# A change to a kernel

A Trainium2 kernel in Tile for eight cores. Each change is traced through the code before it is run; then its result is given, and at the end why.

## The inputs

From the reference program:

~~~python
D_MODEL = 2048
BATCH = 1
SEQ = 256
DEPTH = 1
D_MIX = D_MODEL
D_RG = D_MIX // 2
D_S5 = D_MIX - D_RG
RG_HEADS = 16
RG_HEAD_DIM = D_RG // RG_HEADS
RG_CONV_W = 4
RG_C = 8.0
S5_GROUP = 16
S5_GROUPS = D_S5 // S5_GROUP
S5_STATE = 64
DT_MIN = 1e-3
DT_MAX = 1e-1
D_FF = 3 * D_MODEL
FFN_CONV_W = 3
EPS = 1e-6
D_IN = 2 * D_RG + D_S5
kernel_name = "hymba_style_rglru_s5_convffn_block"
_first_inputs = setup_float32
_narrow_inputs = setup_float32
~~~

The reference program's inputs, by name, type and shape, before any split over the cores:

~~~text
x: bfloat16 [1, 256, 2048]
norm1_g: bfloat16 [1, 2048]
w_in: bfloat16 [1, 2048, 3072]
rg_conv_w: bfloat16 [1, 4, 1024]
rg_conv_b: bfloat16 [1, 1024]
rg_wa: bfloat16 [1, 16, 64, 64]
rg_ba: bfloat16 [1, 1024]
rg_wi: bfloat16 [1, 16, 64, 64]
rg_bi: bfloat16 [1, 1024]
rg_lambda: bfloat16 [1, 1024]
s5_log_dt: bfloat16 [1, 64]
s5_a_re: bfloat16 [1, 64, 64]
s5_a_im: bfloat16 [1, 64, 64]
s5_b_re: bfloat16 [1, 64, 64, 16]
s5_b_im: bfloat16 [1, 64, 64, 16]
s5_c_re: bfloat16 [1, 64, 16, 64]
s5_c_im: bfloat16 [1, 64, 16, 64]
s5_d: bfloat16 [1, 1024]
s5_w_glu: bfloat16 [1, 1024, 1024]
s5_b_glu: bfloat16 [1, 1024]
out_norm_rg_g: bfloat16 [1, 1024]
out_norm_s5_g: bfloat16 [1, 1024]
w_out: bfloat16 [1, 2048, 2048]
norm2_g: bfloat16 [1, 2048]
ffn_w_up: bfloat16 [1, 2048, 12288]
ffn_conv_w: bfloat16 [1, 3, 12288]
ffn_conv_b: bfloat16 [1, 12288]
ffn_w_down: bfloat16 [1, 6144, 2048]
final_norm_g: bfloat16 [2048]
~~~

## The kernel

This version passes the check below.

~~~python
import math
from contextlib import ExitStack
import concourse.bass as bass
import concourse.tile as tile
from concourse import mybir
ALL = ("core_a", "core_b", "hbm")
F32 = mybir.dt.float32
BF = mybir.dt.bfloat16
I32 = mybir.dt.int32
ACT = mybir.ActivationFunctionType
ALU = mybir.AluOpType
AX = mybir.AxisListType
L = 4
NC_ = 256 // L
T = 256
EPS = 1e-6
GROUPS = [list(range(8))]
def input_shard_spec():
    return {
        "rg_conv_w": (None, None, ALL),
        "rg_conv_b": (None, ALL),
        "rg_wa": (None, ALL, None, None),
        "rg_ba": (None, ALL),
        "rg_wi": (None, ALL, None, None),
        "rg_bi": (None, ALL),
        "rg_lambda": (None, ALL),
        "s5_log_dt": (None, ALL),
        "s5_a_re": (None, ALL, None),
        "s5_a_im": (None, ALL, None),
        "s5_b_re": (None, ALL, None, None),
        "s5_b_im": (None, ALL, None, None),
        "s5_c_re": (None, ALL, None, None),
        "s5_c_im": (None, ALL, None, None),
        "s5_d": (None, ALL),
        "s5_w_glu": (None, None, ALL),
        "s5_b_glu": (None, ALL),
        "w_out": (None, None, ALL),
        "out_norm_rg_g": (None, ALL),
        "out_norm_s5_g": (None, ALL),
        "norm2_g": (None, ALL),
        "ffn_w_down": (None, None, ALL),
        "final_norm_g": (ALL,),
    }
def kernel(tc: tile.TileContext, ins: dict, outs: list) -> None:
    nc = tc.nc
    out = outs[0]
    pid = nc.partition_id()
    V, S, G, PE, SP = nc.vector, nc.scalar, nc.gpsimd, nc.tensor, nc.sync
    def tt(eng, o, a, b, op):
        return eng.tensor_tensor(out=o, in0=a, in1=b, op=op)
    def ts(eng, o, a, s1, s2, op0, op1=None):
        if op1 is None:
            return eng.tensor_scalar(out=o, in0=a, scalar1=s1, scalar2=None, op0=op0)
        return eng.tensor_scalar(out=o, in0=a, scalar1=s1, scalar2=s2, op0=op0, op1=op1)
    def stt(o, a, s, b, op0, op1):
        return V.scalar_tensor_tensor(out=o, in0=a, scalar=s, in1=b, op0=op0, op1=op1)
    es, es2 = ExitStack(), ExitStack()
    with (
        tc.sbuf_pool(name="sb", bufs=1) as sb,
        tc.sbuf_pool(name="wk", bufs=2) as wk,
        tc.sbuf_pool(name="tp2", bufs=6) as tp2,
        tc.sbuf_pool(name="tp1", bufs=9) as tp1,
        tc.psum_pool(name="ps", bufs=8) as ps,
        tc.manual_schedule(),
    ):
        def st(shape, dt, name):
            return sb.tile(shape, dt, name=name)
        def tg_(shape, dt, tag, name):
            return sb.tile(shape, dt, tag=tag, name=name)
        def f2k(shape, name):
            return tp2.tile(shape, F32, tag="f2k", name=name)
        def f1k(name):
            return tp1.tile([128, 256], F32, tag="f1k", name=name)
        def bank():
            return ps.tile([128, 512], F32, tag="s", name="s")
        n1_all = st([128, 9, 2], F32, "n1_all")
        z_all = st([128, 8, 256], BF, "z_all")
        rg_all = st([128, 8, 256], BF, "rg_all")
        s5_all = st([128, 8, 256], BF, "s5_all")
        x1a = st([128, 2, 8, 256], BF, "x1a")
        x1_all = [x1a[:, m] for m in range(2)]
        sq_all = [st([128, 9, n], F32, f"sq_all{n}") for n in (4, 2)]
        first = [t_[:] for t_ in (z_all, rg_all, s5_all, x1a)] + [t_[:, 0:8] for t_ in (n1_all, *sq_all)]
        idf = st([128, 128], F32, "idf")
        G.memset(idf[:], 0.0)
        cc = es.enter_context(tc.collective(replica_groups=GROUPS, shared_outs=first, sems=8))
        sems = list(cc.sems)
        def gather(dst, src):
            sem = sems.pop(0)
            pat = "R p f -> S p R f" if len(src.shape) == 2 else "R p a f -> S p R a f"
            inc = cc.remote_dma_broadcast_einops(dst, src, remote_sem=sem, repeat=pat)
            cc.wait_inc(sem, inc, acquire=[dst])
        G.affine_select(out=idf[:], in_=idf[:], compare_op=ALU.not_equal, fill=1.0, base=0,
                        pattern=[[-1, 128]], channel_multiplier=1)
        idb = st([128, 128], BF, "idb")
        V.tensor_copy(out=idb[:], in_=idf[:])
        onesf = st([128, 128], F32, "onesf")
        V.memset(onesf[:], 1.0)
        hpi = st([128, 1], F32, "hpi")
        V.memset(hpi[:], 1.5707963)
        onesb = st([128, 1], BF, "onesb")
        V.memset(onesb[:], 1.0 / 1024)
        onesh = st([128, 1], BF, "onesh")
        V.memset(onesh[:], 1.0 / 2048)
        mhalf = st([128, 4], F32, "mhalf")
        V.memset(mhalf[:], -0.5)
        wz = st([128, 256], BF, "wz")
        V.memset(wz[:], 0.0)
        def warm(n, rhs=None):
            p_ = bank()
            rhs = wz[:] if rhs is None else rhs
            for _ in range(n):
                PE.matmul(out=p_[:, 0:256], lhsT=wz[:, 0:128], rhs=rhs, start=True, stop=True)
        warm(8)
        X = st([128, L, 2, 4, 2, 16], BF, "X")
        V.memset(X[:], 0.0)
        gw = st([128, 2, 128], BF, "gw")
        V.memset(gw[:], 0.0)
        KT = st([128, L, 128], BF, "KT")
        V.memset(KT[:], 0.0)
        rho = st([128, 4, 2, NC_], F32, "rho")
        V.memset(rho[:], 0.0)
        u_rg = st([128, 260], BF, "u_rg")
        V.memset(u_rg[:, 0:4], 0.0)
        for t_ in (n1_all, *sq_all):
            V.memset(t_[:, 8], EPS)
        H = st([128, 4, 2, NC_ + 2], BF, "H")
        V.memset(H[:, :, :, 0:2], 0.0)
        x_sb = tg_([128, 2, 2048], BF, "xf", "x_sb")
        x_src = ins["x"][0].rearrange("(h p) d -> p h d", p=128)
        one = lambda k: ins[k][0].rearrange("(n c) -> n c", c=128)
        prow0 = st([28, 128], BF, "prow0")
        scr = st([128, 2], F32, "scr")
        b_sb = st([128, 2, 4, 16], BF, "b_sb")
        c_sb = st([128, 2, 64], BF, "c_sb")
        def xload(c):
            SP.dma_start(out=x_sb[:, :, c * 1024:(c + 1) * 1024], in_=x_src[:, :, c * 1024:(c + 1) * 1024])
        xload(0)
        for r0, n, s_ in (
            (0, 4, ins["s5_a_re"][0].rearrange("(i g) p -> i (g p)", g=2)),
            (4, 4, ins["s5_a_im"][0].rearrange("(i g) p -> i (g p)", g=2)),
            (24, 4, ins["s5_log_dt"][0].rearrange("(i g) -> i g", g=2).unsqueeze(2).to_broadcast([4, 2, 64])),
            (8, 16, one("norm1_g")),
        ):
            SP.dma_start(out=prow0[r0:r0 + n, :], in_=s_)
        xload(1)
        def touch(func, k=0):
            S.activation(out=scr[:, k:k + 1], in_=onesf[:, 0:1], func=func)
        touch(ACT.Exp)
        x_own = st([128, 2, 256], BF, "x_own")
        SP.dma_start(out=x_own[:], in_=x_src[:, :, bass.ds(pid * 256, 256)])
        prow1 = st([9, 128], BF, "prow1")
        C1 = {"cw": 0, "cb": 4, "lam": 5, "ba": 6, "bi": 7, "d": 8}
        NM = {"cb": "rg_conv_b", "lam": "rg_lambda", "ba": "rg_ba", "bi": "rg_bi", "d": "s5_d"}
        def row1(*keys):
            for k in keys:
                if k == "cw":
                    SP.dma_start(out=prow1[0:4, :], in_=ins["rg_conv_w"][0])
                else:
                    SP.dma_start(out=prow1[C1[k]:C1[k] + 1, :], in_=one(NM[k]))
        w_in = tg_([128, 16, 3, 128], BF, "wh", "w_in")
        wi_src = ins["w_in"][0].rearrange("(k p) (s c) -> p k s c", p=128, s=3)
        def win(s_, c):
            SP.dma_start(out=w_in[:, c * 8:(c + 1) * 8, s_, :],
                         in_=wi_src[:, c * 8:(c + 1) * 8, s_, bass.ds(pid * 128, 128)])
        def gwl(r, nm):
            for h in range(2):
                SP.dma_start(out=gw[h * 64:(h + 1) * 64, r, h * 64:(h + 1) * 64], in_=ins[nm][0, h])
        for r, nm in enumerate(("re", "im")):
            SP.dma_start(out=b_sb[:, r], in_=ins["s5_b_" + nm][0].rearrange("(i g) p h -> (g p) i h", g=2))
        win(2, 0)
        for r, nm in enumerate(("re", "im")):
            SP.dma_start(out=c_sb[:, r], in_=ins["s5_c_" + nm][0].rearrange("g h p -> (g h) p"))
        row1("cw", "cb", "lam")
        win(2, 1)
        row1("ba", "bi", "d")
        win(0, 0)
        win(0, 1)
        gwl(0, "rg_wa")
        gwl(1, "rg_wi")
        win(1, 0)
        prow2 = st([6, 9, 128], BF, "prow2")
        C2 = {"g2": 48, "bg": 50, "grg": 51, "gs5": 52}
        fw_src = ins["ffn_conv_w"][0].rearrange("k (s c) -> s k c", s=2)
        fb_src = ins["ffn_conv_b"][0].rearrange("(s c) -> s c", s=2)
        for i, k in enumerate(("s5_b_glu", "out_norm_rg_g", "out_norm_s5_g")):
            SP.dma_start(out=prow2[2 + i:3 + i, 8, :], in_=one(k))
        win(1, 1)
        SP.dma_start(out=prow2[0:2, 8, :], in_=one("norm2_g"))
        for s_ in range(2):
            SP.dma_start(out=prow2[:, 3 * s_:3 * s_ + 3, :],
                         in_=fw_src[s_, :, bass.ds(pid * 768, 768)].rearrange("k (n c) -> n k c", c=128))
        w_glu = st([128, 8, 128], BF, "w_glu")
        SP.dma_start(out=w_glu[:], in_=ins["s5_w_glu"][0].rearrange("(k p) c -> p k c", p=128))
        SP.dma_start(out=prow2[:, 6:8, :], in_=fb_src[:, bass.ds(pid * 768, 768)].rearrange("s (n c) -> n s c", c=128))
        w_up = st([128, 16, 2, 768], BF, "w_up")
        wu_src = ins["ffn_w_up"][0].rearrange("(k p) (s c) -> p k s c", p=128, s=2)
        w_dn = st([128, 8, 6, 256], BF, "w_dn")
        wd_src = ins["ffn_w_down"][0].rearrange("(r b p) c -> p r b c", p=128, b=6)
        chunks = [("up", q, c, s_) for q in range(3) for c in range(4) for s_ in range(2)]
        chunks += [("dn", c, 0, 0) for c in range(8)]
        def weights(n, behind=None):
            for i in range(n):
                kind, hf, c, s_ = chunks.pop(0)
                if kind == "up":
                    dst = w_up[:, c * 4:(c + 1) * 4, s_, hf * 256:hf * 256 + 256]
                    mark = w_up[0:1, c * 4, s_, hf * 256:hf * 256 + 2]
                    src = wu_src[:, c * 4:(c + 1) * 4, s_, bass.ds(pid * 768 + hf * 256, 256)]
                else:
                    dst, mark, src = w_dn[:, hf], w_dn[0:1, hf, 0, 0:2], wd_src[:, hf]
                if i == 0 and behind is not None:
                    behind.memset(mark, 0.0)
                SP.dma_start(out=dst, in_=src)
        class Rstd:
            def __init__(self, name):
                self.name = name
            def power(self, ms, eng=None):
                self.rs = st([128, ms.shape[1]], F32, "rs_" + self.name)
                if eng is S:
                    iv_ = st([128, ms.shape[1]], F32, "iv_" + self.name)
                    V.reciprocal(out=iv_[:], in_=ms)
                    S.activation(out=self.rs[:], in_=iv_[:], func=ACT.Sqrt)
                else:
                    tt(G, self.rs[:], ms, mhalf[:, 0:ms.shape[1]], ALU.pow)
            def spread(self, o=0):
                self.ps = bank()
                for h in range(2):
                    PE.matmul(out=self.ps[:, h * 128:(h + 1) * 128],
                              lhsT=self.rs[:, o + h:o + h + 1].to_broadcast([128, 128]), rhs=idf[:],
                              start=True, stop=True)
                return self.ps
            def copy(self, eng=None):
                rb = st([128, 256], F32, "rb_" + self.name)
                if eng is S:
                    S.activation(out=rb[:], in_=self.ps[:, 0:256], func=ACT.Copy)
                else:
                    V.tensor_copy(out=rb[:], in_=self.ps[:, 0:256])
                return rb
        def total(dst, name):
            s2 = st([128, dst.shape[2]], F32, "s2_" + name)
            V.tensor_reduce(out=s2[:], in_=dst[:].rearrange("p r h -> p h r"), axis=AX.X, op=ALU.add)
            return s2[:]
        xT = tg_([128, 16, 256], BF, "xo", "xT")
        def xtr(c):
            xb = bank()
            xtv = xb[:].bitcast(BF).rearrange("p (k t) -> p k t", t=256)
            for k in range(4):
                for h in range(2):
                    PE.transpose(out=xtv[:, k, h * 128:(h + 1) * 128],
                                 in_=x_sb[:, h, (4 * c + k) * 128:(4 * c + k + 1) * 128], identity=idb[:])
            return xtv
        KS = L + 1
        kx = st([128, KS], F32, "kx")
        G.iota(kx[:], pattern=[[1, KS]], base=0, channel_multiplier=0, allow_small_or_imprecise_dtypes=True)
        kc = st([128, NC_], F32, "kc")
        G.iota(kc[:], pattern=[[L, NC_]], base=0, channel_multiplier=0, allow_small_or_imprecise_dtypes=True)
        pi = st([128, 1], I32, "pi")
        G.iota(pi[:], pattern=[[0, 1]], base=0, channel_multiplier=1)
        pj = st([128, 2], I32, "pj")
        ts(V, pj[:, 0:1], pi[:], 4, 1, ALU.arith_shift_right, ALU.bitwise_and)
        msk = st([128, 2], F32, "msk")
        V.tensor_copy(out=msk[:, 1:2], in_=pj[:, 0:1])
        ts(V, msk[:, 0:1], msk[:, 1:2], -1.0, 1.0, ALU.mult, ALU.add)
        p0 = bank()
        p0v = p0[:, 0:14].bitcast(BF)
        PE.transpose(out=p0v, in_=prow0[:], identity=idb[0:28, 0:28])
        xtb = [xtr(0), xtr(1)]
        P0 = st([128, 24], F32, "P0")
        V.tensor_copy(out=P0[:], in_=p0v[:, 0:24])
        are, aim = P0[:, 0:4], P0[:, 4:8]
        dt = st([128, 4], F32, "dt")
        S.activation(out=dt[:], in_=p0v[:, 24:28], func=ACT.Exp)
        a2 = P0[:, 0:8].rearrange("p (r i) -> p r i", r=2)
        ad = st([128, 2, 4], F32, "ad")
        tt(V, ad[:], a2, dt[:].unsqueeze(1).to_broadcast([128, 2, 4]), ALU.mult)
        magt = st([128, 4, KS], F32, "magt")
        tt(V, magt[:], ad[:, 0].unsqueeze(2).to_broadcast([128, 4, KS]),
           kx[:].unsqueeze(1).to_broadcast([128, 4, KS]), ALU.mult)
        mag = st([128, 4, KS], F32, "mag")
        S.activation(out=mag[:], in_=magt[:], func=ACT.Exp)
        MAGIC = 12582912.0
        fr = st([128, 3, 4], F32, "fr")
        stt(fr[:, 0], aim, 1.0 / (2 * math.pi), dt[:], ALU.mult, ALU.mult)
        angs, rnds = st([128, 2, 4, KS], F32, "angs"), st([128, 4, KS], F32, "rnds")
        angc = f2k([128, 2, 4, NC_], "angc")
        rndc = f2k([128, 4, NC_], "rndc")
        def angles(eng, f, kt, n, ang, rnd):
            tt(eng, ang[:, 1], f.unsqueeze(2).to_broadcast([128, 4, n]),
               kt[:].unsqueeze(1).to_broadcast([128, 4, n]), ALU.mult)
            ts(eng, rnd[:], ang[:, 1], MAGIC, -MAGIC, ALU.add, ALU.add)
            if eng is V:
                tt(eng, ang[:, 1], ang[:, 1], rnd[:], ALU.subtract)
        def fold(ang):
            stt(ang[:, 0], ang[:, 1], -1.0, ang[:, 1], ALU.mult, ALU.max)
        def sincos(dst, ang):
            S.activation(out=dst[0], in_=ang[0], func=ACT.Sin, scale=-6.283185, bias=hpi[:])
            S.activation(out=dst[1], in_=ang[1], func=ACT.Sin, scale=6.283185)
        angles(V, fr[:, 0], kx, KS, angs, rnds)
        fold(angs)
        ts(V, fr[:, 1], fr[:, 0], MAGIC, -MAGIC, ALU.add, ALU.add)
        tt(V, fr[:, 2], fr[:, 0], fr[:, 1], ALU.subtract)
        angles(G, fr[:, 2], kc, NC_, angc, rndc)
        css = st([128, 2, 4, KS], F32, "css")
        sincos((css[:, 0], css[:, 1]), (angs[:, 0], angs[:, 1]))
        sm = st([128, 8, 4], F32, "sm")
        tt(V, sm[:, 0:2], a2, a2, ALU.mult)
        tt(V, sm[:, 0], sm[:, 0], sm[:, 1], ALU.add)
        V.reciprocal(out=sm[:, 1], in_=sm[:, 0])
        iv = st([128, 2, 4], F32, "iv")
        tt(V, iv[:], a2, sm[:, 1].unsqueeze(1).to_broadcast([128, 2, 4]), ALU.mult)
        def xt_act(ks):
            for k in ks:
                S.activation(out=xT[:, k, :], in_=xtb[k // 4][:, k % 4], func=ACT.Copy, scale=P0[:, 8 + k:9 + k])
        xtb += [xtr(2), xtr(3)]
        ssq = st([128, 2], F32, "ssq")
        junk = st([128, 256], BF, "junk")
        for h in range(2):
            S.activation(out=junk[:], in_=x_own[:, h], func=ACT.Square, scale=2048 ** -0.5,
                         accum_out=ssq[:, h:h + 1])
        gather(n1_all[:, 0:8], ssq[:])
        tt(G, angc[:, 1], angc[:, 1], rndc[:], ALU.subtract)
        xt_act([4, 5, 6, 7, 0, 1, 2, 3])
        warm(9)
        w_out = tg_([128, 16, 256], BF, "xf", "w_out")
        wo_src = ins["w_out"][0].rearrange("(k p) c -> p k c", p=128)
        for c in range(2):
            SP.dma_start(out=w_out[:, 8 * c:8 * c + 8], in_=wo_src[:, 8 * c:8 * c + 8])
        weights(1)
        Ak = st([128, 2, 4, KS], F32, "Ak")
        tt(V, Ak[:], css[:], mag[:].unsqueeze(1).to_broadcast([128, 2, 4, KS]), ALU.mult)
        ni = Ak[:, 1, :, 1]
        ts(V, sm[:, 2], Ak[:, 0, :, 1], -1.0, None, ALU.add)
        tt(V, sm[:, 4], ni, iv[:, 1], ALU.mult)
        tt(V, sm[:, 5], ni, iv[:, 0], ALU.mult)
        tt(V, sm[:, 3], sm[:, 2], iv[:, 0], ALU.mult)
        tt(V, sm[:, 6], sm[:, 2], iv[:, 1], ALU.mult)
        tt(V, sm[:, 3], sm[:, 3], sm[:, 4], ALU.add)
        tt(V, sm[:, 5], sm[:, 5], sm[:, 6], ALU.subtract)
        sre = sm[:, 3].unsqueeze(1).unsqueeze(3).to_broadcast([128, 2, 4, L])
        sim = sm[:, 5].unsqueeze(1).unsqueeze(3).to_broadcast([128, 2, 4, L])
        wt = st([128, 2, 2, 4, L], F32, "wt")
        w_ = st([128, 2, 4, L], F32, "w_")
        A01 = Ak[:, :, :, 0:L]
        tt(V, wt[:, 0], A01, sre, ALU.mult)
        tt(V, wt[:, 1], A01, sim, ALU.mult)
        tt(V, w_[:, 0], wt[:, 0, 0], wt[:, 1, 1], ALU.subtract)
        tt(V, w_[:, 1], wt[:, 1, 0], wt[:, 0, 1], ALU.add)
        def proj(s_, ks, p_=None, last=False):
            first = p_ is None
            if first:
                p_ = bank()
            for n, k in enumerate(ks):
                PE.matmul(out=p_[:, 0:256], lhsT=w_in[:, k, s_, :], rhs=xT[:, k, :],
                          start=(first and n == 0), stop=(last and n == len(ks) - 1))
            return p_
        cbx = tg_([128, 3072], F32, "ch", "cbx")
        bx = cbx[:, 2048:3072].rearrange("p (a i j c) -> p a i j c", a=4, i=4, j=L)
        cx = cbx[:, 0:2048].rearrange("p (a i j c) -> p a i j c", a=4, i=4, j=L)
        def bc_b(r):
            return b_sb[:, r].unsqueeze(2).to_broadcast([128, 4, L, 16])
        def bc_w(r):
            return w_[:, r].unsqueeze(3).to_broadcast([128, 4, L, 16])
        def x_half(r):
            for h in range(2):
                pr = slice(64 * h, 64 * h + 64)
                tt(V, X[pr, :, r, :, h, :].rearrange("p t i c -> p i t c"), bx[pr, 2 * r], bx[pr, 2 * r + 1],
                   ALU.subtract if r == 0 else ALU.add)
        def x_transposes(r):
            wtp = bank()
            wtv = wtp[:, 0:256].bitcast(BF).rearrange("p (n s) -> p n s", s=128)
            for t_ in range(L):
                PE.transpose(out=wtv[:, t_, :], in_=X[:, t_, r].rearrange("p i g c -> p (i g c)"), identity=idb[:])
            return wtv
        def c1(k, i=0):
            return P1[:, C1[k] + i:C1[k] + i + 1]
        def bc_c(r):
            return CT[:, r].unsqueeze(2).to_broadcast([128, 4, L, 32])
        def bc_a(r):
            return Ak[:, r, :, 1:L + 1].unsqueeze(3).to_broadcast([128, 4, L, 32])
        tt(V, bx[:, 0], bc_b(0), bc_w(0), ALU.mult)
        tt(V, bx[:, 1], bc_b(1), bc_w(1), ALU.mult)
        tt(G, bx[:, 3], bc_b(0), bc_w(1), ALU.mult)
        xc = st([128, 2, 2, 64], BF, "xc")
        for h in range(2):
            ts(G, xc[:, :, h, :], c_sb[:], msk[:, h:h + 1], 0.0, ALU.mult, ALU.add)
        x_half(0)
        tt(V, bx[:, 2], bc_b(1), bc_w(0), ALU.mult)
        n1 = Rstd("n1")
        n1.power(total(n1_all, "n1"))
        x_half(1)
        G.tensor_copy(out=rho[:, :, :, 1:NC_], in_=mag[:, :, L:L + 1].unsqueeze(3).to_broadcast([128, 4, 2, NC_ - 1]))
        tt(V, xT[:, 8:12, :], xtb[2], P0[:, 16:20].unsqueeze(2).to_broadcast([128, 4, 256]), ALU.mult)
        fold(angc)
        WT = st([128, 2 * L, 128], BF, "WT")
        pj5 = None
        for k in range(4, 8):
            pj5 = proj(2, [k], pj5)
            warm(1)
        wtv0 = x_transposes(0)
        ctp = bank()
        ctv = ctp[:, 0:128].bitcast(BF).rearrange("p (r c) -> p r c", r=2)
        for r in range(2):
            PE.transpose(out=ctv[:, r], in_=xc[:, r].rearrange("p h s -> p (h s)"), identity=idb[:])
        CT = st([128, 3, 4, 32], BF, "CT")
        S.activation(out=CT[:, 0:2], in_=ctv.rearrange("p r (i c) -> p r i c", i=4), func=ACT.Copy)
        S.activation(out=CT[:, 2], in_=ctv[:, 1].rearrange("p (i c) -> p i c", i=4), func=ACT.Copy, scale=-1.0)
        V.tensor_copy(out=WT[:, 0:L], in_=wtv0)
        xt_act([12, 13, 14, 15])
        CP = st([128, 2, 4, L, 32], BF, "CP")
        tt(G, cx[:, 0], bc_c(0), bc_a(0), ALU.mult)
        tt(G, cx[:, 1], bc_c(2), bc_a(1), ALU.mult)
        tt(G, CP[:, 0], cx[:, 0], cx[:, 1], ALU.add)
        tt(G, cx[:, 2], bc_c(0), bc_a(1), ALU.mult)
        tt(G, cx[:, 3], bc_c(2), bc_a(0), ALU.mult)
        tt(G, CP[:, 1], cx[:, 3], cx[:, 2], ALU.subtract)
        proj(2, [0, 1, 2, 3], pj5)
        wtv1 = x_transposes(1)
        V.tensor_copy(out=WT[:, L:2 * L], in_=wtv1)
        n1.spread()
        rb1 = n1.copy(S)
        p1 = bank()
        p1v = p1[:, 0:5].bitcast(BF)[:, 0:9]
        PE.transpose(out=p1v, in_=prow1[:], identity=idb[0:9, 0:9])
        proj(2, [8, 9, 10, 11], pj5)
        P1 = st([128, 9], F32, "P1")
        S.activation(out=P1[:], in_=p1v, func=ACT.Copy)
        proj(2, [12, 13, 14, 15], pj5, last=True)
        tcs = st([128, 2, 4, 2, NC_], F32, "tcs")
        sincos((tcs[:, 0], tcs[:, 1]),
               [angc[:, a].unsqueeze(2).to_broadcast([128, 4, 2, NC_]) for a in range(2)])
        tcos, tsin = tcs[:, 0], tcs[:, 1]
        u_s5 = st([128, L, NC_], BF, "u_s5")
        tt(V, u_s5[:].rearrange("p j c -> p c j"), pj5[:, 0:256].rearrange("p (c j) -> p c j", j=L),
           rb1[:].rearrange("p (c j) -> p c j", j=L), ALU.mult)
        dgc = st([128, 5, 128], BF, "dgc")
        for k in range(5):
            S.activation(out=dgc[:, k], in_=idf[:], func=ACT.Copy, scale=c1("cw", k) if k < 4 else c1("d"))
        spm = st([128, 4], F32, "spm")
        S.activation(out=spm[:, 3:4], in_=c1("lam"), func=ACT.Softplus, scale=-1.0)
        touch(ACT.Gelu_apprx_tanh, 1)
        hb = st([128, 4], F32, "hb")
        ts(V, hb[:, 0:2], P1[:, 6:8], 0.5, None, ALU.mult)
        pjr = proj(0, range(3))
        pcos, psin = f2k([128, 4, 2, NC_], "pcos"), f2k([128, 4, 2, NC_], "psin")
        for i in range(4):
            vp = bank()
            for r in range(2):
                for j in range(L):
                    PE.matmul(out=vp[:, r * NC_:(r + 1) * NC_],
                              lhsT=WT[32 * i:32 * i + 32, r * L + L - 1 - j, :],
                              rhs=u_s5[32 * i:32 * i + 32, j, :], start=(j == 0), stop=(j == L - 1),
                              tile_position=(32 * i, 0))
            vv = vp[:, 0:2 * NC_].rearrange("p (r c) -> p r c", r=2)
            tt(V, pcos[:, i], vv, tcos[:, i], ALU.mult)
            tt(V, psin[:, i], vv, tsin[:, i], ALU.mult)
        proj(0, range(3, 16), pjr, last=True)
        vr = f2k([128, 4, 2, NC_], "vr")
        tt(V, vr[:, :, 0], pcos[:, :, 0], psin[:, :, 1], ALU.add)
        tt(V, vr[:, :, 1], pcos[:, :, 1], psin[:, :, 0], ALU.subtract)
        tt(V, u_rg[:, 4:260], pjr[:, 0:256], rb1[:], ALU.mult)
        cp = bank()
        for k in range(4):
            PE.matmul(out=cp[:, 0:256], lhsT=dgc[:, k, :], rhs=u_rg[:, 1 + k:257 + k], start=(k == 0), stop=(k == 3))
        uc = st([128, 256], BF, "uc")
        S.activation(out=uc[:], in_=cp[:, 0:256], func=ACT.Identity, bias=c1("cb"))
        gs = f2k([128, 4, 2, NC_], "gs")
        fl = lambda t_: t_[:].rearrange("p i r c -> p (i r c)")
        V.tensor_tensor_scan(out=fl(gs), data0=fl(rho), data1=fl(vr), initial=0.0, op0=ALU.mult, op1=ALU.add)
        ts(V, spm[:, 0:1], spm[:, 3:4], 2.0, None, ALU.mult)
        kp = bank()
        kpv = kp[:, 0:L * 32].rearrange("p (t c) -> p t c", t=L)
        for i in range(4):
            for t_ in range(L):
                for r in range(2):
                    PE.matmul(out=kpv[32 * i:32 * i + 32, t_, :], lhsT=X[:, t_, r, i].rearrange("p g c -> p (g c)"),
                              rhs=CT[:, 2 * r, i, :], start=(r == 0), stop=(r == 1),
                              skip_group_check=True, tile_position=(0, 32 * i))
        for i in range(4):
            S.activation(out=KT[32 * i:32 * i + 32, :, 32 * i:32 * i + 32], in_=kpv[32 * i:32 * i + 32], func=ACT.Copy)
        gp = bank()
        gp2 = bank()
        PE.matmul(out=gp[:, 0:256], lhsT=gw[:, 0, :], rhs=uc[:], start=True, stop=True)
        PE.matmul(out=gp2[:, 0:256], lhsT=gw[:, 1, :], rhs=uc[:], start=True, stop=True)
        tr, ti = f1k("tr"), f1k("ti")
        S.activation(out=tr[:], in_=gp[:, 0:256], func=ACT.Tanh, scale=0.5, bias=hb[:, 0:1])
        th = f1k("th")
        S.activation(out=th[:], in_=tr[:], func=ACT.Tanh, scale=spm[:, 0:1], bias=spm[:, 0:1])
        S.activation(out=ti[:], in_=gp2[:, 0:256], func=ACT.Tanh, scale=0.5, bias=hb[:, 1:2])
        p2 = bank()
        p2v = p2[:, 0:27].bitcast(BF)
        for a in range(8):
            PE.transpose(out=p2v[:, 6 * a:6 * a + 6], in_=prow2[:, a, :], identity=idb[0:6, 0:6])
        PE.transpose(out=p2v[:, 48:53], in_=prow2[0:5, 8, :], identity=idb[0:5, 0:5])
        xop = bank()
        xov = xop[:, 0:256].bitcast(BF).rearrange("p (m t) -> p m t", m=2)
        for m in range(2):
            for h in range(2):
                PE.transpose(out=xov[:, m, h * 128:(h + 1) * 128], in_=x_own[:, h, m * 128:(m + 1) * 128],
                             identity=idb[:])
        P2 = st([128, 54], F32, "P2")
        c2 = lambda k, i=0: P2[:, C2[k] + i:C2[k] + i + 1]
        hc, hs = st([128, 4, 2, NC_], BF, "hc"), st([128, 4, 2, NC_], BF, "hs")
        tt(V, hc[:], gs[:], tcos, ALU.mult)
        tt(V, hs[:], gs[:], tsin, ALU.mult)
        tt(V, H[:, :, 0, 2:], hc[:, :, 0], hs[:, :, 1], ALU.subtract)
        tt(V, H[:, :, 1, 2:], hc[:, :, 1], hs[:, :, 0], ALU.add)
        V.tensor_copy(out=P2[:, 0:53], in_=p2v[:, 0:53])
        yp = bank()
        yv = yp[:, 0:256].rearrange("p (j c) -> p j c", j=L)
        for t_ in range(L):
            PE.matmul(out=yv[:, t_:L, :], lhsT=KT[:, t_, :], rhs=u_s5[:, 0:L - t_, :],
                      start=(t_ == 0), stop=False, skip_group_check=True)
        PE.matmul(out=yv, lhsT=dgc[:, 4], rhs=u_s5[:], start=False, stop=False, skip_group_check=True)
        for j in range(L):
            for i in range(4):
                for r in range(2):
                    PE.matmul(out=yv[32 * i:32 * i + 32, j, :], lhsT=CP[:, r, i, j, :],
                              rhs=H[:, i, r, 1:NC_ + 1], start=False, stop=(j == L - 1 and r == 1),
                              skip_group_check=True, tile_position=(0, 32 * i))
        pjg = proj(1, range(16), last=True)
        z = st([128, 256], BF, "z")
        S.activation(out=z[:].rearrange("p (c j) -> p j c", j=L), in_=yv, func=ACT.Gelu_apprx_tanh)
        gather(z_all[:], z[:])
        weights(3, G)
        ts(G, hb[:, 2:3], c2("bg"), 0.5, 0.0, ALU.mult, ALU.add)
        ts(G, hb[:, 3:4], c2("gs5"), 0.5, 0.0, ALU.mult, ALU.add)
        zh = f1k("zh")
        ts(G, zh[:], z[:], 0.5, 0.0, ALU.mult, ALU.add)
        zhg = f1k("zhg")
        ts(G, zhg[:], z[:], hb[:, 3:4], 0.0, ALU.mult, ALU.add)
        mu = f1k("mu")
        S.activation(out=mu[:], in_=th[:], func=ACT.Sqrt)
        rc = f1k("rc")
        ts(V, rc[:], th[:], 1.0, None, ALU.add)
        V.reciprocal(out=rc[:], in_=rc[:])
        gi = f1k("gi")
        stt(gi[:], ti[:], 1.0, uc[:], ALU.add, ALU.mult)
        a_ = f1k("a_")
        ts(V, a_[:], rc[:], 2.0, -1.0, ALU.mult, ALU.add)
        tt(V, gi[:], gi[:], rc[:], ALU.mult)
        gate = st([128, 256], F32, "gate")
        tt(V, gate[:], pjg[:, 0:256], rb1[:], ALU.mult)
        gg = f1k("gg")
        S.activation(out=gg[:], in_=gate[:], func=ACT.Gelu_apprx_tanh)
        bb = f1k("bb")
        tt(V, bb[:], mu[:], gi[:], ALU.mult)
        hh = f1k("hh")
        V.tensor_tensor_scan(out=hh[:], data0=a_[:], data1=bb[:], initial=0.0, op0=ALU.mult, op1=ALU.add)
        yrg = f1k("yrg")
        tt(V, yrg[:], gg[:], hh[:], ALU.mult)
        yrgg = st([128, 256], BF, "yrgg")
        ts(V, yrgg[:], yrg[:], c2("grg"), None, ALU.mult)
        gather(rg_all[:], yrgg[:])
        def sums(sq, so, one_):
            sp_ = bank()
            n = sq.shape[1]
            for h in range(2):
                for m in range(n):
                    PE.matmul(out=sp_[:, h:h + 1], lhsT=sq[:, m, h * 128:(h + 1) * 128], rhs=one_[:],
                              start=(m == 0), stop=(m == n - 1))
            V.tensor_copy(out=so, in_=sp_[:, 0:2])
        gl = bank()
        for k in range(8):
            PE.matmul(out=gl[:, 0:256], lhsT=w_glu[:, k, :], rhs=z_all[:, k, :], start=(k == 0), stop=(k == 7))
        warm(8)
        tg = f1k("tg")
        S.activation(out=tg[:], in_=gl[:, 0:256], func=ACT.Tanh, scale=0.5, bias=hb[:, 2:3])
        sqr = st([128, 1, 256], BF, "sqr")
        S.activation(out=sqr[:, 0], in_=yrg[:], func=ACT.Square)
        ys5g = st([128, 256], BF, "ys5g")
        stt(ys5g[:], tg[:], 1.0, zhg[:], ALU.add, ALU.mult)
        gather(s5_all[:], ys5g[:])
        ys5 = f1k("ys5")
        stt(ys5[:], tg[:], 1.0, zh[:], ALU.add, ALU.mult)
        sqs = st([128, 1, 256], BF, "sqs")
        S.activation(out=sqs[:, 0], in_=ys5[:], func=ACT.Square)
        def out_mm(hf, src, m, ks=range(8), p_=None):
            p_ = bank() if p_ is None else p_
            for k in ks:
                PE.matmul(out=p_[:, 0:256], lhsT=w_out[:, 8 * hf + k, m * 128:(m + 1) * 128],
                          rhs=src[:, k, :], start=(k == 0), stop=(k == 7))
            return p_
        so = st([128, 4], F32, "so")
        sums(sqr, so[:, 0:2], onesb)
        warm(6)
        sums(sqs, so[:, 2:4], onesb)
        gather(sq_all[0][:, 0:8], so[:])
        weights(5, G)
        xrs = st([128, 2, 256], F32, "xrs")
        xrg = f2k([128, 2, 256], "xrg")
        V.tensor_copy(out=xrs[:], in_=xov)
        for m in range(2):
            ts(V, xrg[:, m], xrs[:, m], c2("g2", m), None, ALU.mult)
        warm(5)
        nm = Rstd("mix")
        touch(ACT.Sqrt)
        opr = [out_mm(0, rg_all, 0), out_mm(0, rg_all, 1, range(0, 3))]
        ops = [out_mm(1, s5_all, 0)]
        nm.power(total(sq_all[0], "mix"), S)
        rb_rg = nm.spread(0)
        rb_s5 = nm.spread(2)
        out_mm(0, rg_all, 1, range(3, 8), opr[1])
        ops.append(out_mm(1, s5_all, 1))
        xq, xs = f2k([128, 2, 256], "xq"), f2k([128, 2, 256], "xs")
        xqg, xsg = f2k([128, 2, 256], "xqg"), f2k([128, 2, 256], "xsg")
        x1g = st([128, 2, 256], BF, "x1g")
        rbs = f1k("rbs")
        xqs = lambda m: S.activation(out=xq[:, m], in_=opr[m][:, 0:256], func=ACT.Copy)
        xss = lambda m: S.activation(out=xs[:, m], in_=ops[m][:, 0:256], func=ACT.Copy)
        g2s = lambda o_, p_, m: S.activation(out=o_[:, m], in_=p_[:, 0:256], func=ACT.Copy, scale=c2("g2", m))
        g2s(xqg, opr[0], 0)
        xqs(0)
        g2s(xsg, ops[0], 0)
        S.activation(out=rbs[:], in_=rb_rg[:, 0:256], func=ACT.Copy)
        g2s(xqg, opr[1], 1)
        xqs(1)
        g2s(xsg, ops[1], 1)
        xss(0)
        xss(1)
        for m in range(2):
            tt(V, xqg[:, m], xqg[:, m], rb_rg[:, 0:256], ALU.mult)
            tt(V, xrg[:, m], xrg[:, m], xqg[:, m], ALU.add)
            tt(V, xsg[:, m], xsg[:, m], rb_s5[:, 0:256], ALU.mult)
            tt(V, x1g[:, m], xrg[:, m], xsg[:, m], ALU.add)
            tt(G, xq[:, m], xq[:, m], rbs[:], ALU.mult)
            tt(G, xq[:, m], xq[:, m], xrs[:, m], ALU.add)
            gather(x1_all[m], x1g[:, m])
        weights(3, G)
        touch(ACT.Gelu_apprx_tanh, 1)
        warm(6)
        tt(V, xs[:], xs[:], rb_s5[:, 0:256].unsqueeze(1).to_broadcast([128, 2, 256]), ALU.mult)
        x1 = f2k([128, 2, 256], "x1")
        tt(V, x1[:], xs[:], xq[:], ALU.add)
        x1q = st([128, 2, 256], BF, "x1q")
        S.activation(out=x1q[:], in_=x1[:], func=ACT.Square)
        x1b = st([128, 2, 256], BF, "x1b")
        so1 = st([128, 2], F32, "so1")
        def up_mm(ups, b, order, first, last):
            for s_ in range(2):
                idx = [n for n, o_ in enumerate(order) if o_[0] == s_]
                for n in idx[:1]:
                    order[n] += ("a",) if first else ()
                for n in idx[-1:]:
                    order[n] += ("z",) if last else ()
            for s_, m, r, *fl_ in order:
                PE.matmul(out=ups[s_][:, 0:256], lhsT=w_up[:, 2 * r + m, s_, b * 128:(b + 1) * 128],
                          rhs=x1_all[m][:, r, :], start="a" in fl_, stop="z" in fl_)
        ups = [bank(), bank()]
        up_mm(ups, 0, [(s_, 0, r) for r in range(8) for s_ in range(2)], True, False)
        sums(x1q, so1[:], onesh)
        gather(sq_all[1][:, 0:8], so1[:])
        V.tensor_copy(out=x1b[:], in_=x1[:])
        weights(len(chunks), G)
        fg = st([128, 256], BF, "fg")
        SP.dma_start(out=fg[:], in_=ins["final_norm_g"][:].unsqueeze(0).to_broadcast([128, 256]))
        n2 = Rstd("n2")
        n2.power(total(sq_all[1], "x1"))
        es.close()
        h_lo = tg_([128, 3, 8, 256], BF, "wh", "h_lo")
        h_hi = tg_([128, 3, 8, 256], BF, "ch", "h_hi")
        h_all = [(h_lo if b < 3 else h_hi)[:, b % 3] for b in range(6)]
        o_all = tg_([128, 2, 8, 256], BF, "xo", "o_all")
        oq_all = st([128, 2, 8, 1], F32, "oq_all")
        second = [h_lo, h_hi, o_all, oq_all]
        cc = es2.enter_context(tc.collective(replica_groups=GROUPS, shared_outs=[t_[:] for t_ in second], sems=10))
        sems = list(cc.sems)
        order = lambda: [(s_, m, r) for s_ in range(2) for m in range(2) for r in range(8)]
        convs = {}
        def scale_up(b, s_, p_):
            ub = f2k([128, 258], "ub")
            V.memset(ub[:, 0:2], 0.0)
            tt(V, ub[:, 2:258], p_[:, 0:256], rbb[:], ALU.mult)
            cg = f1k("cg")
            S.activation(out=cg[:], in_=ub[:, 2:258], func=ACT.Identity, scale=P2[:, (3 * s_ + 2) * 6 + b:(3 * s_ + 2) * 6 + b + 1],
                         bias=P2[:, 36 + 6 * s_ + b:37 + 6 * s_ + b])
            convs[b, s_] = ub, cg
        def conv(b, s_):
            ub, cg = convs[b, s_]
            for k in (1, 0):
                c_ = (3 * s_ + k) * 6 + b
                stt(cg[:], ub[:, k:k + 256], P2[:, c_:c_ + 1], cg[:], ALU.mult, ALU.add)
            if s_ == 0:
                ge = f1k("ge")
                S.activation(out=ge[:], in_=cg[:], func=ACT.Gelu_apprx_tanh)
                convs[b, 0] = ge
            else:
                hb_ = st([128, 256], BF, f"hb_{b}")
                tt(V, hb_[:], convs[b, 0][:], cg[:], ALU.mult)
                gather(h_all[b], hb_[:])
        halves = []
        for b in range(6):
            if b == 0:
                up_mm(ups, 0, [(s_, 1, r) for s_ in range(2) for r in range(8)], False, True)
                nxt = [bank(), bank()]
                up_mm(nxt, 1, order()[:8], True, False)
                n2.spread()
                rbb = n2.copy()
            elif b == 1:
                rest = order()
                rest[16] += ("a",)
                up_mm(ups, 1, rest[8:], False, True)
            else:
                up_mm(ups, b, order(), True, True)
            for s_ in range(2):
                scale_up(b, s_, ups[s_])
                if halves:
                    conv(*halves[-1])
                halves.append((b, s_))
            ups = nxt if b == 0 else [bank(), bank()] if b < 5 else None
        conv(*halves[-1])
        def finish(h):
            o2 = st([128, 1], F32, f"o2{h}")
            V.tensor_reduce(out=o2[:], in_=oq_all[:, h].rearrange("p r o -> p (r o)"), axis=AX.X, op=ALU.add)
            ms = st([128, 1], F32, f"ms{h}")
            ts(V, ms[:], o2[:], 1.0 / 2048, EPS, ALU.mult, ALU.add)
            rs = st([128, 1], F32, f"rs{h}")
            tt(G, rs[:], ms[:], mhalf[:, 0:1], ALU.pow)
            fin = (z_all if h == 0 else rg_all)
            for c in range(2):
                ts(V, fin[:, 4 * c:4 * c + 4], o_all[:, h, 4 * c:4 * c + 4], rs[:], None, ALU.mult)
                SP.dma_start(out=out[0, h * 128:(h + 1) * 128, c * 1024:(c + 1) * 1024],
                             in_=fin[:, 4 * c:4 * c + 4].rearrange("p r c -> p (r c)"))
        dns = [bank(), bank()]
        def down(h, bs):
            for b in bs:
                if b == 0:
                    for m in range(2):
                        PE.matmul(out=dns[h][:, m * 128:(m + 1) * 128], lhsT=x1b[:, m, h * 128:(h + 1) * 128],
                                  rhs=idb[:], start=(m == 0), stop=False, skip_group_check=True)
                for r in range(8):
                    PE.matmul(out=dns[h][:, 0:256], lhsT=h_all[b][:, r, h * 128:(h + 1) * 128], rhs=w_dn[:, r, b, :],
                              start=False, stop=(b == 5 and r == 7), skip_group_check=True)
        for h in range(2):
            if h == 0:
                down(0, range(5))
                down(1, range(1))
                down(0, [5])
            else:
                down(1, range(1, 6))
                finish(0)
            oq = st([128, 1], F32, f"oq{h}")
            og = st([128, 256], BF, f"og{h}")
            S.activation(out=f1k("ju")[:], in_=dns[h][:, 0:256], func=ACT.Square, accum_out=oq[:])
            gather(oq_all[:, h], oq[:])
            tt(V, og[:], dns[h][:, 0:256], fg[:], ALU.mult)
            gather(o_all[:, h], og[:])
        finish(1)
        es2.close()
~~~

## The check

Each version is built for the chip and then run in the instruction-level simulator with its race detector on. The run must end, and the outputs must be finite and agree with the reference within bounds. A version can fail by a data race, a semaphore race, a deadlock, NaN or inf, wrong values, a read of memory that it has not written, or a refusal by the build. The simulator fills memory that was never written with NaN and refuses most reads of bytes that still belong to an earlier tile. Tile gives a tile its slot at its first write; tiles of one tag take their slots in the order in which the code first writes them, while other ready work may be reordered; a deadlock over slots is found when the kernel is built. The race detector takes semaphore waits and drains, with what follows from them, as order. Queue order serves between TensorE's matmuls and transposes, except in the row-tile case below; on another engine it does not order a compute instruction's write after an earlier compute instruction's read, whatever the distance. It also counts as data races, when nothing orders them, two engines on one PSUM bank and 32-partition quadrant, reads included; two matmuls from different row tiles of one tiling mode into one bank and quadrant; and two Pool instructions in which different Q7 cores both read or both write the same 16 partitions, the cores being counted from each operand's start partition. A wait on an engine's compute instruction covers its earlier compute instructions. Most reads of SBUF or PSUM bytes last written under another tensor's name are refused, padding included.

## Change 1, to the kernel above

~~~diff
--- before.py
+++ after.py
@@ -3,6 +3,7 @@
 import concourse.bass as bass
 import concourse.tile as tile
 from concourse import mybir
+from concourse.libnrt import PhysicalAddress, get_dma_mask_from_physical, logical_to_physical_core_id
 ALL = ("core_a", "core_b", "hbm")
 F32 = mybir.dt.float32
 BF = mybir.dt.bfloat16
@@ -198,7 +199,7 @@
         w_dn = st([128, 8, 6, 256], BF, "w_dn")
         wd_src = ins["ffn_w_down"][0].rearrange("(r b p) c -> p r b c", p=128, b=6)
         chunks = [("up", q, c, s_) for q in range(3) for c in range(4) for s_ in range(2)]
-        chunks += [("dn", c, 0, 0) for c in range(8)]
+        chunks += [("dn", b, 0, 0) for b in range(6)]
         def weights(n, behind=None):
             for i in range(n):
                 kind, hf, c, s_ = chunks.pop(0)
@@ -207,7 +208,7 @@
                     mark = w_up[0:1, c * 4, s_, hf * 256:hf * 256 + 2]
                     src = wu_src[:, c * 4:(c + 1) * 4, s_, bass.ds(pid * 768 + hf * 256, 256)]
                 else:
-                    dst, mark, src = w_dn[:, hf], w_dn[0:1, hf, 0, 0:2], wd_src[:, hf]
+                    dst, mark, src = w_dn[:, :, hf], w_dn[0:1, 0, hf, 0:2], wd_src[:, :, hf]
                 if i == 0 and behind is not None:
                     behind.memset(mark, 0.0)
                 SP.dma_start(out=dst, in_=src)
@@ -323,8 +324,7 @@
         warm(9)
         w_out = tg_([128, 16, 256], BF, "xf", "w_out")
         wo_src = ins["w_out"][0].rearrange("(k p) c -> p k c", p=128)
-        for c in range(2):
-            SP.dma_start(out=w_out[:, 8 * c:8 * c + 8], in_=wo_src[:, 8 * c:8 * c + 8])
+        SP.dma_start(out=w_out[:, 0:8], in_=wo_src[:, 0:8])
         weights(1)
         Ak = st([128, 2, 4, KS], F32, "Ak")
         tt(V, Ak[:], css[:], mag[:].unsqueeze(1).to_broadcast([128, 2, 4, KS]), ALU.mult)
@@ -425,7 +425,7 @@
         P1 = st([128, 9], F32, "P1")
         S.activation(out=P1[:], in_=p1v, func=ACT.Copy)
         proj(2, [12, 13, 14, 15], pj5, last=True)
-        tcs = st([128, 2, 4, 2, NC_], F32, "tcs")
+        tcs = st([128, 2, 4, 2, NC_], BF, "tcs")
         sincos((tcs[:, 0], tcs[:, 1]),
                [angc[:, a].unsqueeze(2).to_broadcast([128, 4, 2, NC_]) for a in range(2)])
         tcos, tsin = tcs[:, 0], tcs[:, 1]
@@ -438,10 +438,11 @@
         spm = st([128, 4], F32, "spm")
         S.activation(out=spm[:, 3:4], in_=c1("lam"), func=ACT.Softplus, scale=-1.0)
         touch(ACT.Gelu_apprx_tanh, 1)
+        ts(G, spm[:, 0:1], spm[:, 3:4], 2.0, 0.0, ALU.mult, ALU.add)
         hb = st([128, 4], F32, "hb")
         ts(V, hb[:, 0:2], P1[:, 6:8], 0.5, None, ALU.mult)
         pjr = proj(0, range(3))
-        pcos, psin = f2k([128, 4, 2, NC_], "pcos"), f2k([128, 4, 2, NC_], "psin")
+        pcos, psin = st([128, 4, 2, NC_], BF, "pcos"), st([128, 4, 2, NC_], BF, "psin")
         for i in range(4):
             vp = bank()
             for r in range(2):
@@ -454,7 +455,7 @@
             tt(V, pcos[:, i], vv, tcos[:, i], ALU.mult)
             tt(V, psin[:, i], vv, tsin[:, i], ALU.mult)
         proj(0, range(3, 16), pjr, last=True)
-        vr = f2k([128, 4, 2, NC_], "vr")
+        vr = st([128, 4, 2, NC_], BF, "vr")
         tt(V, vr[:, :, 0], pcos[:, :, 0], psin[:, :, 1], ALU.add)
         tt(V, vr[:, :, 1], pcos[:, :, 1], psin[:, :, 0], ALU.subtract)
         tt(V, u_rg[:, 4:260], pjr[:, 0:256], rb1[:], ALU.mult)
@@ -463,10 +464,9 @@
             PE.matmul(out=cp[:, 0:256], lhsT=dgc[:, k, :], rhs=u_rg[:, 1 + k:257 + k], start=(k == 0), stop=(k == 3))
         uc = st([128, 256], BF, "uc")
         S.activation(out=uc[:], in_=cp[:, 0:256], func=ACT.Identity, bias=c1("cb"))
-        gs = f2k([128, 4, 2, NC_], "gs")
+        gs = st([128, 4, 2, NC_], BF, "gs")
         fl = lambda t_: t_[:].rearrange("p i r c -> p (i r c)")
         V.tensor_tensor_scan(out=fl(gs), data0=fl(rho), data1=fl(vr), initial=0.0, op0=ALU.mult, op1=ALU.add)
-        ts(V, spm[:, 0:1], spm[:, 3:4], 2.0, None, ALU.mult)
         kp = bank()
         kpv = kp[:, 0:L * 32].rearrange("p (t c) -> p t c", t=L)
         for i in range(4):
@@ -499,7 +499,7 @@
                              identity=idb[:])
         P2 = st([128, 54], F32, "P2")
         c2 = lambda k, i=0: P2[:, C2[k] + i:C2[k] + i + 1]
-        hc, hs = st([128, 4, 2, NC_], BF, "hc"), st([128, 4, 2, NC_], BF, "hs")
+        hc, hs = pcos, psin
         tt(V, hc[:], gs[:], tcos, ALU.mult)
         tt(V, hs[:], gs[:], tsin, ALU.mult)
         tt(V, H[:, :, 0, 2:], hc[:, :, 0], hs[:, :, 1], ALU.subtract)
@@ -521,36 +521,38 @@
         z = st([128, 256], BF, "z")
         S.activation(out=z[:].rearrange("p (c j) -> p j c", j=L), in_=yv, func=ACT.Gelu_apprx_tanh)
         gather(z_all[:], z[:])
-        weights(3, G)
+        G.memset(w_out[0:1, 8, 0:2], 0.0)
+        SP.dma_start(out=w_out[:, 8:16], in_=wo_src[:, 8:16])
+        weights(1)
         ts(G, hb[:, 2:3], c2("bg"), 0.5, 0.0, ALU.mult, ALU.add)
         ts(G, hb[:, 3:4], c2("gs5"), 0.5, 0.0, ALU.mult, ALU.add)
+        gi = f1k("gi")
         zh = f1k("zh")
         ts(G, zh[:], z[:], 0.5, 0.0, ALU.mult, ALU.add)
         zhg = f1k("zhg")
         ts(G, zhg[:], z[:], hb[:, 3:4], 0.0, ALU.mult, ALU.add)
+        stt(gi[:], ti[:], 1.0, uc[:], ALU.add, ALU.mult)
         mu = f1k("mu")
         S.activation(out=mu[:], in_=th[:], func=ACT.Sqrt)
         rc = f1k("rc")
         ts(V, rc[:], th[:], 1.0, None, ALU.add)
         V.reciprocal(out=rc[:], in_=rc[:])
-        gi = f1k("gi")
-        stt(gi[:], ti[:], 1.0, uc[:], ALU.add, ALU.mult)
         a_ = f1k("a_")
         ts(V, a_[:], rc[:], 2.0, -1.0, ALU.mult, ALU.add)
-        tt(V, gi[:], gi[:], rc[:], ALU.mult)
         gate = st([128, 256], F32, "gate")
         tt(V, gate[:], pjg[:, 0:256], rb1[:], ALU.mult)
         gg = f1k("gg")
         S.activation(out=gg[:], in_=gate[:], func=ACT.Gelu_apprx_tanh)
         bb = f1k("bb")
-        tt(V, bb[:], mu[:], gi[:], ALU.mult)
+        tt(V, bb[:], rc[:], mu[:], ALU.mult)
+        tt(V, bb[:], bb[:], gi[:], ALU.mult)
         hh = f1k("hh")
         V.tensor_tensor_scan(out=hh[:], data0=a_[:], data1=bb[:], initial=0.0, op0=ALU.mult, op1=ALU.add)
+        yrgg = st([128, 256], BF, "yrgg")
+        stt(yrgg[:], gg[:], c2("grg"), hh[:], ALU.mult, ALU.mult)
+        gather(rg_all[:], yrgg[:])
         yrg = f1k("yrg")
         tt(V, yrg[:], gg[:], hh[:], ALU.mult)
-        yrgg = st([128, 256], BF, "yrgg")
-        ts(V, yrgg[:], yrg[:], c2("grg"), None, ALU.mult)
-        gather(rg_all[:], yrgg[:])
         def sums(sq, so, one_):
             sp_ = bank()
             n = sq.shape[1]
@@ -595,9 +597,10 @@
         nm = Rstd("mix")
         touch(ACT.Sqrt)
         opr = [out_mm(0, rg_all, 0), out_mm(0, rg_all, 1, range(0, 3))]
-        ops = [out_mm(1, s5_all, 0)]
+        ops = [out_mm(1, s5_all, 0, range(0, 5))]
         nm.power(total(sq_all[0], "mix"), S)
         rb_rg = nm.spread(0)
+        out_mm(1, s5_all, 0, range(5, 8), ops[0])
         rb_s5 = nm.spread(2)
         out_mm(0, rg_all, 1, range(3, 8), opr[1])
         ops.append(out_mm(1, s5_all, 1))
@@ -611,21 +614,22 @@
         g2s(xqg, opr[0], 0)
         xqs(0)
         g2s(xsg, ops[0], 0)
-        S.activation(out=rbs[:], in_=rb_rg[:, 0:256], func=ACT.Copy)
-        g2s(xqg, opr[1], 1)
-        xqs(1)
-        g2s(xsg, ops[1], 1)
-        xss(0)
-        xss(1)
         for m in range(2):
             tt(V, xqg[:, m], xqg[:, m], rb_rg[:, 0:256], ALU.mult)
+            if m == 0:
+                S.activation(out=rbs[:], in_=rb_rg[:, 0:256], func=ACT.Copy)
+                g2s(xqg, opr[1], 1)
+                xqs(1)
+                g2s(xsg, ops[1], 1)
+                xss(0)
+                xss(1)
             tt(V, xrg[:, m], xrg[:, m], xqg[:, m], ALU.add)
             tt(V, xsg[:, m], xsg[:, m], rb_s5[:, 0:256], ALU.mult)
             tt(V, x1g[:, m], xrg[:, m], xsg[:, m], ALU.add)
             tt(G, xq[:, m], xq[:, m], rbs[:], ALU.mult)
+            gather(x1_all[m], x1g[:, m])
+            weights(1 + 2 * m, G)
             tt(G, xq[:, m], xq[:, m], xrs[:, m], ALU.add)
-            gather(x1_all[m], x1g[:, m])
-        weights(3, G)
         touch(ACT.Gelu_apprx_tanh, 1)
         warm(6)
         tt(V, xs[:], xs[:], rb_s5[:, 0:256].unsqueeze(1).to_broadcast([128, 2, 256]), ALU.mult)
@@ -650,7 +654,7 @@
         sums(x1q, so1[:], onesh)
         gather(sq_all[1][:, 0:8], so1[:])
         V.tensor_copy(out=x1b[:], in_=x1[:])
-        weights(len(chunks), G)
+        weights(len(chunks) - 5, G)
         fg = st([128, 256], BF, "fg")
         SP.dma_start(out=fg[:], in_=ins["final_norm_g"][:].unsqueeze(0).to_broadcast([128, 256]))
         n2 = Rstd("n2")
@@ -660,9 +664,11 @@
         h_hi = tg_([128, 3, 8, 256], BF, "ch", "h_hi")
         h_all = [(h_lo if b < 3 else h_hi)[:, b % 3] for b in range(6)]
         o_all = tg_([128, 2, 8, 256], BF, "xo", "o_all")
-        oq_all = st([128, 2, 8, 1], F32, "oq_all")
-        second = [h_lo, h_hi, o_all, oq_all]
-        cc = es2.enter_context(tc.collective(replica_groups=GROUPS, shared_outs=[t_[:] for t_ in second], sems=10))
+        oq_all = st([128, 2, 9, 1], F32, "oq_all")
+        V.memset(oq_all[:, :, 8], EPS)
+        S.activation(out=o_all[:], in_=wz[:].unsqueeze(1).unsqueeze(1).to_broadcast([128, 2, 8, 256]), func=ACT.Copy)
+        second = [t_[:] for t_ in (h_lo, h_hi, o_all)] + [oq_all[:, h, 0:8] for h in range(2)]
+        cc = es2.enter_context(tc.collective(replica_groups=GROUPS, shared_outs=second, sems=10))
         sems = list(cc.sems)
         order = lambda: [(s_, m, r) for s_ in range(2) for m in range(2) for r in range(8)]
         convs = {}
@@ -687,6 +693,7 @@
                 hb_ = st([128, 256], BF, f"hb_{b}")
                 tt(V, hb_[:], convs[b, 0][:], cg[:], ALU.mult)
                 gather(h_all[b], hb_[:])
+                weights(min(1, len(chunks)), G)
         halves = []
         for b in range(6):
             if b == 0:
@@ -711,16 +718,16 @@
         def finish(h):
             o2 = st([128, 1], F32, f"o2{h}")
             V.tensor_reduce(out=o2[:], in_=oq_all[:, h].rearrange("p r o -> p (r o)"), axis=AX.X, op=ALU.add)
-            ms = st([128, 1], F32, f"ms{h}")
-            ts(V, ms[:], o2[:], 1.0 / 2048, EPS, ALU.mult, ALU.add)
+            V.reciprocal(out=o2[:], in_=o2[:])
             rs = st([128, 1], F32, f"rs{h}")
-            tt(G, rs[:], ms[:], mhalf[:, 0:1], ALU.pow)
+            S.activation(out=rs[:], in_=o2[:], func=ACT.Sqrt)
             fin = (z_all if h == 0 else rg_all)
             for c in range(2):
                 ts(V, fin[:, 4 * c:4 * c + 4], o_all[:, h, 4 * c:4 * c + 4], rs[:], None, ALU.mult)
                 SP.dma_start(out=out[0, h * 128:(h + 1) * 128, c * 1024:(c + 1) * 1024],
                              in_=fin[:, 4 * c:4 * c + 4].rearrange("p r c -> p (r c)"))
         dns = [bank(), bank()]
+        touch(ACT.Sqrt)
         def down(h, bs):
             for b in bs:
                 if b == 0:
@@ -730,19 +737,31 @@
                 for r in range(8):
                     PE.matmul(out=dns[h][:, 0:256], lhsT=h_all[b][:, r, h * 128:(h + 1) * 128], rhs=w_dn[:, r, b, :],
                               start=False, stop=(b == 5 and r == 7), skip_group_check=True)
+        def collect(h, og):
+            sem = sems.pop(0)
+            for arm in tc.SwitchCoreId([mybir.EngineType.Pool], n=256):
+                rank, node = arm.logical % 8, arm.node_id_4
+                base = arm.logical - rank
+                phys = [logical_to_physical_core_id(base + r, node) for r in range(8)]
+                masks = [get_dma_mask_from_physical(p_, phys[0]) for p_ in phys]
+                to = PhysicalAddress.from_phys(phys[0], node_id=node)
+                cc.remote_dma(o_all[:, h, rank], og[:], remote_sem=sem, pid=to.pnc, routing_id=to.rid,
+                              dma_engine_mask=masks[rank])
+                if rank == 0:
+                    cc.wait_inc(sem, sum(bin(m_).count("1") for m_ in masks), acquire=[o_all[:, h]])
         for h in range(2):
             if h == 0:
                 down(0, range(5))
-                down(1, range(1))
+                down(1, range(2))
                 down(0, [5])
             else:
-                down(1, range(1, 6))
+                down(1, range(2, 6))
                 finish(0)
             oq = st([128, 1], F32, f"oq{h}")
             og = st([128, 256], BF, f"og{h}")
-            S.activation(out=f1k("ju")[:], in_=dns[h][:, 0:256], func=ACT.Square, accum_out=oq[:])
-            gather(oq_all[:, h], oq[:])
             tt(V, og[:], dns[h][:, 0:256], fg[:], ALU.mult)
-            gather(o_all[:, h], og[:])
+            collect(h, og)
+            S.activation(out=f1k("ju")[:], in_=dns[h][:, 0:256], func=ACT.Square, scale=2048 ** -0.5, accum_out=oq[:])
+            gather(oq_all[:, h, 0:8], oq[:])
         finish(1)
         es2.close()
~~~

### Trace

1. Hunks in diff order.
 - Import of three address helpers.
 - `chunks`: 8 "dn" entries become 6, one per `b`; `dst`, `mark` and `src` are indexed on the block axis.
 - `w_out` (tag xf): only rows 0:8 load early; 8:16 load after `gather(z_all...)`, behind a Pool memset.
 - `tcs`, `pcos`, `psin`, `vr`, `gs` become BF; the last four leave tag f2k; `hc, hs` alias `pcos, psin`.
 - `spm[:, 0:1]` moves to Pool.
 - `gi`, `bb`, `yrgg`, `yrg` are reordered or refactored (tag f1k).
 - `ops[0]` is split around `nm.spread(0)`; six of the nine ACT evacuations move into the `m` loop, as do the `weights` calls.
 - `weights(len(chunks) - 5, G)`, plus one call per block `b`, in its second `conv`.
 - `oq_all` grows to 9 columns, with an EPS memset; `o_all` is zero-filled by ACT; `second` holds slices.
 - `finish` uses reciprocal and Sqrt; `collect` replaces the `o_all` gather; `down(1, ...)` is split at 2.

2. Are all weight chunks loaded before use? There are 24 up + 6 dn = 30. The calls take 1, 1, 5, 1, 3 = 11, then `len(chunks) - 5` = 14, giving 25. Six calls of `weights(min(1, len(chunks)), G)` take 1,1,1,1,1,0. At the first `up_mm`, 11 chunks are issued and q=0 needs 8. All up chunks precede the `for b in range(6)` loop. The 25th chunk is dn 0; dn 1..5 follow convs 0..4, all before `down`. Every read has a prior writer.

3. Shapes: `wd_src` is p r b c, so `wd_src[:, :, hf]` is [128, 8, 256], and `w_dn[:, :, hf]` is the same. The mark is two BF elements of partition 0, rewritten by the DMA behind it. Tile tracks that write-after-write.

4. `w_out`: the first DMA takes the xf slot after `x_sb` is released. Rows 8:16 are written by `SP.dma_start(out=w_out[:, 8:16]...)`, before `out_mm(1, s5_all, ...)` reads rows 8 + k. `out_mm(0, ...)` reads rows 0..7 only. Closed.

5. Space: `tcs` goes from 4096 to 2048 B; `hc` and `hs` remove 2 × 1024 B; `pcos`, `psin`, `vr`, `gs` add 4 × 1024 B. The net is 0, apart from 8 B in `oq_all`.

6. Does aliasing `hc` onto `pcos` race? `pcos` is read by the two `vr` adds on VectorE; `hc` is written later, after the scan. The scan reads `vr`, and `hc` reads `gs`, so true dependencies with semaphores stand between the reads and the write, and Tile tracks the tile accesses itself. The four final reads of `hc`/`hs` follow. Values: the products with `gs` land in the same bytes only after `vr` exists. No stale use.

7. Is the scan legal with BF `vr` and `gs` and F32 `rho`? VectorE computes fp32 internally and converts each stream, as the Trainium skill states under "VectorE: DVE Perf Modes". Each output element is rounded to BF; whether the builder objects to that on a scan is not shown. The rounding is about 0.4% on terms that became BF in `H` anyway, so a value failure is unlikely.

8. f1k, 9 slots: written in the order tr, th, ti, zh, zhg, gi, mu, rc, a_, gg, bb, hh, yrg, tg, ys5. Could a slot never free? At `gg`, `tr` is dead after `th` and `ti` after `gi`. At `bb` and `hh`, `ti` and `th` are free. At `yrg`, `mu`, `rc`, `gi` or `a_` are free. `zh` and `zhg` must live past `tg`, but several other slots are available. Strict rotation would have put `zh` under the 13th tile in the old order as well (tile 4), which would have been a cycle there; so slots come from the free ones.

9. Algebra: `bb = rc*mu*gi` equals the old product. `yrgg = (gg*c2)*hh` equals the old one. `yrg` is still written before `sqr`. The Pool `spm` line follows the Softplus that writes column 3 and precedes `th`.

10. `ops[0]`: k 0..4, then a spread into another bank, then k 5..7 with `p_=ops[0]`; start only at k=0, stop at 7. In the `m` loop, at m=0 `xqg[:, 0]` is already written; `rbs`, `xqg[:, 1]`, `xsg[:, 1]` are written inside m=0, before their reads. `rb_rg` is read by VectorE and ACT in one bank; Tile serializes a same-bank pair of two engines. `xq` is finished before `x1` reads it. Same number of banks.

11. Norm: ACT Square with scale 2048^-0.5 sums x²/2048; column 8 holds EPS; the reduction runs over 9 columns; sqrt(1/o2) is the old rsqrt. `oq_all[:, h, 0:8]` is [128, 8, 1], which the gather pattern takes. Column 8 is outside the gather's destination `oq_all[:, h, 0:8]`, so no remote write touches it.

12. Semaphores: the second collective has 10; 6 for h, 2 for `collect`, 2 for oq. Exactly consumed.

13. `collect`: each rank sends `og` to rank 0's `o_all[:, h, rank]`; only rank 0 waits, for the sum of bits of all eight masks. Each sender uses `masks[rank]`, so the total matches if each masked engine increments once; that unit is not printed. Rank 0's acquire covers `o_all[:, h]` before `finish` reads it. `og`'s `tt` is written earlier in the loop.

14. Can rank 0's zero fill race with arriving data? The fill precedes `enter_context`, with `o_all` listed in `shared_outs`; peers wait for ready signals, and these must follow rank 0's earlier accesses to the shared tile. The fill also takes the xo slot after `xT`'s last read. Closed as far as printed lines go.

15. Could Pool queues form a cycle? Rank 0 waits in `collect(0)` for the peers' sends; the peers send `og` in `collect(0)` without waiting, then wait in the oq gather for rank 0, which issues its oq after its wait. At h=1 the same holds. No cycle.

16. Ranks 1..7 then read `o_all` as zeros: the ACT fill wrote it, so nothing unwritten is read, and no remote data arrives there, so no missing acquire races. Their `out` becomes finite zeros. Is that wrong values? Only if the check compares every core's output; the comparison's core is not printed. The fill of `o_all` fits a design where only rank 0's copy counts.

17. PSUM at the tail: `tt` reads `dns[h]` before ACT's Square, two engines on one bank, ordered by Tile. `down(1, range(2))` and `down(1, range(2, 6))` cover each b once; start at b=0, stop at b=5, in separate banks.

18. Weighing: no certain fault was found. The riskiest access is the one-way send into rank 0's `o_all`, ordered by `shared_outs` and closed by `cc.wait_inc(sem, sum(...), acquire=[o_all[:, h]])`. Remaining risks are the zero outputs on other ranks, the mask-based count and the BF scan. The forecast is a pass.

Verdict before the run: it passes the check (chance of passing: 72 in 100).

### Result

The version passed the check.

## Why change 1 passed

A near version read memory that it had not written, or went out of bounds:

~~~text
concourse.bass_interp.WorkerFailure: Worker process crashed during simulation: 4 (exit code 1), 7 (exit code 1)
Worker 4 raised RuntimeError: Attempt to read data for sbuf tensor o_all_905 (id: 128) accessed memory that's potentially conflicting with
- xT_219 (line 70, id: 39)
(The other workers' errors are in this exception's `raised`, and on stderr.)
~~~

From that version to this one (the hunks that bear on the fault; 18 others are left out):

~~~diff
--- before.py
+++ after.py
@@ -662,7 +665,9 @@
         h_all = [(h_lo if b < 3 else h_hi)[:, b % 3] for b in range(6)]
         o_all = tg_([128, 2, 8, 256], BF, "xo", "o_all")
-        oq_all = st([128, 2, 8, 1], F32, "oq_all")
-        second = [h_lo, h_hi, o_all, oq_all]
-        cc = es2.enter_context(tc.collective(replica_groups=GROUPS, shared_outs=[t_[:] for t_ in second], sems=10))
+        oq_all = st([128, 2, 9, 1], F32, "oq_all")
+        V.memset(oq_all[:, :, 8], EPS)
+        S.activation(out=o_all[:], in_=wz[:].unsqueeze(1).unsqueeze(1).to_broadcast([128, 2, 8, 256]), func=ACT.Copy)
+        second = [t_[:] for t_ in (h_lo, h_hi, o_all)] + [oq_all[:, h, 0:8] for h in range(2)]
+        cc = es2.enter_context(tc.collective(replica_groups=GROUPS, shared_outs=second, sems=10))
         sems = list(cc.sems)
         order = lambda: [(s_, m, r) for s_ in range(2) for m in range(2) for r in range(8)]
~~~

The place most exposed is `o_all` on the seven ranks that receive nothing. `collect` addresses `phys[0]` for every arm, so only rank 0's `o_all[:, h, rank]` is filled remotely. Yet every core runs `finish`, whose `ts(V, fin[:, 4 * c:4 * c + 4], o_all[:, h, ...], rs[:], ...)` reads all eight blocks.

`o_all` also shares tag `xo` with `xT`, so its slot holds bytes last written as `xT`. The rule comes from the check: most reads of bytes last written under another tensor's name are refused.

The line that keeps it right is `S.activation(out=o_all[:], in_=wz[:].unsqueeze(1).unsqueeze(1).to_broadcast([128, 2, 8, 256]), func=ACT.Copy)`. It writes the whole tile under its own name on every core before the second collective opens.

The near version lacks this fill. That it already sends `o_all` to rank 0 alone is inferred, as its `collect` lines are not printed. Its message names exactly that pair of tiles: workers 4 and 7 crashed, and worker 4 read `o_all_905` against `xT_219`; worker 7's error is not shown.

The read in `finish` waits through `acquire=[o_all[:, h]]`. By default `cc.wait_inc` only declares the count; it holds no engine. The read comes after the switch's join, so on every rank it waits for the largest count that any arm announces. On the other ranks nothing arrives and the join itself pads the count up to that total; their products are finite zeros. What a chip does with the unfilled version is not run.

The trace in hindsight. The forecast was right. Step 16 decided it: "the ACT fill wrote it, so nothing unwritten is read". Step 18 put the greatest risk on the send into rank 0 instead; the near run shows that the fill was needed.

Step 15 is false in "Rank 0 waits in `collect(0)`", "then wait in the oq gather for rank 0" and "issues its oq after its wait": `cc.wait_inc` executes nothing by default, and later accesses to the acquired buffer wait. Its "No cycle" stands.

Step 13 is false in "only rank 0 waits": only rank 0's arm announces a count, but the read after the join waits for it on every rank, and the join pads the others.

Two slips change nothing: step 1 gives `yrgg` tag f1k, though it is an `st` tile, and step 6 speaks of two `vr` adds, though one is a subtract.

Step 5 is false in "apart from 8 B": two `ms` tiles of 4 B each were also removed, so the unpadded net is 0.

Step 13's increment unit, step 14's ready signals and step 7's scan legality rested on unprinted behaviour. The pass settles, in the simulator, the count, the BF scan and the zero outputs on other ranks.

To carry over. When a broadcast into a tile that reuses a slot becomes a send to one rank, check that every other rank which still reads the tile writes it first under its own name.
